# A change to a kernel

A Trainium2 kernel in raw Bass. Each change is traced through the code before it is run; then its result is given, and at the end why.

## The inputs

From the reference program:

~~~python
D_MODEL = 1024
BATCH = 1
SEQ = 1024
DEPTH = 1
DEC_BATCH = 1
DEC_SEQ = 256
PAST_LEN = 128
D_MIX = D_MODEL
D_CONV = D_MIX // 2
D_FOURIER = D_MIX - D_CONV
CONV_HEADS = 8
FOURIER_GROUPS = 8
FOURIER_GROUP_DIM = D_FOURIER // FOURIER_GROUPS
CONV_WIDTH = 3
CONV_PAD = (CONV_WIDTH - 1) // 2
D_IN = 3 * D_CONV + D_FOURIER
N_EXPERTS = 16
CAPACITY_FACTOR = 2
D_FF = 2816
EPS = 1e-6
kernel_name = "hybrid_conv_fourier_ec_encoder"
_drawn_inputs = setup_inputs
def setup_inputs(seed: int = 0) -> dict:
    key = jax.random.key(seed)
    ks = jax.random.split(key, 16)
    f32 = jnp.float32
    nrm = lambda k, shape, scale: jax.random.normal(k, shape, f32) * scale
    gain = lambda k, shape: 1.0 + 0.02 * jax.random.normal(k, shape, f32)
    return {
        "x_prompt": jax.random.normal(ks[0], (BATCH, SEQ, D_MODEL), f32),
        "x_sample": jax.random.normal(ks[1], (DEC_BATCH, DEC_SEQ, D_MODEL), f32),
        "norm_mix": gain(ks[2], (DEPTH, D_MODEL)),
        "w_in": nrm(ks[3], (DEPTH, D_MODEL, D_IN), D_MODEL ** -0.5),
        "conv_w": nrm(ks[4], (DEPTH, CONV_WIDTH, D_CONV), CONV_WIDTH ** -0.5),
        "g_conv": gain(ks[5], (DEPTH, D_CONV)),
        "g_fourier": gain(ks[6], (DEPTH, D_FOURIER)),
        "w_out": nrm(ks[7], (DEPTH, D_MIX, D_MODEL), D_MIX ** -0.5),
        "norm_ffn": gain(ks[8], (DEPTH, D_MODEL)),
        "w_router": nrm(ks[9], (DEPTH, D_MODEL, N_EXPERTS), D_MODEL ** -0.5),
        "w_gate": nrm(ks[10], (DEPTH, N_EXPERTS, D_MODEL, D_FF), D_MODEL ** -0.5),
        "w_up": nrm(ks[11], (DEPTH, N_EXPERTS, D_MODEL, D_FF), D_MODEL ** -0.5),
        "w_down": nrm(ks[12], (DEPTH, N_EXPERTS, D_FF, D_MODEL), D_FF ** -0.5),
        "norm_final": gain(ks[13], (D_MODEL,)),
    }
def setup_inputs(seed=0):
    import zlib
    import numpy as np
    out = dict(_drawn_inputs(seed))
    spreads = {}
    factors = {'g_conv': 4.461, 'g_fourier': 4.509, 'norm_ffn': 5.091, 'norm_final': 2.739}
    for name, (base, spread) in spreads.items():
        noise = np.random.default_rng([zlib.crc32(name.encode()), seed]).standard_normal(out[name].shape)
        drawn = base * np.exp(spread * noise) if base else spread * noise
        out[name] = __import__('jax').numpy.asarray(drawn.astype(out[name].dtype))
    for name, factor in factors.items():
        out[name] = (out[name] * factor).astype(out[name].dtype)
    return out
~~~

## The kernel

This version passes the check below. Parts that the changes do not touch are left out, as marked.

~~~python
from contextlib import ExitStack
import concourse.bass as bass
import numpy as np
from concourse import mybir
F32 = mybir.dt.float32
F32R = mybir.dt.float32r
U32 = mybir.dt.uint32
ALU = mybir.AluOpType
ACT = mybir.ActivationFunctionType
AX_X = mybir.AxisListType.X
P = 128
D = 1024
SEQ, DEC = 1024, 256
T = SEQ + DEC
TILES = T // P
DH = D // 2
GROUP = 64
KD = D // P
JH = DH // P
E = 16
# ... lines 21 to 23 left out
CAP, CAPS = 2 * SEQ // E, 2 * DEC // E
C = CAP + CAPS
# ... lines 26 to 38 left out
def build(nc, x, norm_mix, w_in, conv_w, g_conv, g_fourier, w_out, norm_ffn, w_router, w_gate, w_up, w_down,
          norm_final, dft_d, dft_s, out):
    acc = nc.dram_tensor("acc_dram", (T, D), F32).ap()
    xn_d = nc.dram_tensor("xn_dram", (T, D), F32).ap()
    x_t = x.rearrange("(t p) d -> t p d", p=P)
# ... lines 44 to 52 left out
    with ExitStack() as ctx:
        base = 16512
        def at(name, offset, shape, dt=F32):
            return nc.alloc_sbuf_tensor_at(name, shape, dt, offset=base + offset)
        def sem(name):
            return ctx.enter_context(nc.semaphore(name))
# ... lines 59 to 75 stand in the diff
        VW = T + 4
        uc = at("uc", 164 * KB, [P, T])
        v = at("v", 169 * KB, [P, VW])
        tc = at("tc", 175 * KB, [P, T + 2])
        qc = at("qc", 181 * KB, [P, T])
        sqc = at("sqc", 186 * KB, [P, T])
        woc_h = at("woc_h", 140 * KB, [P, JH, D], F32R)
        woc_l = at("woc_l", 156 * KB, [P, JH, D], F32R)
        tab_h = at("tab_h", 172 * KB, [P, HB, LARGE], F32R)
        tab_l = at("tab_l", 172 * KB + HB * LARGE * 4, [P, HB, LARGE], F32R)
        tsm = at("tsm", 100 * KB, [P, 2, SMALL], F32R)
        qf = at("qf", 103 * KB, [P, T])
        sqf = at("sqf", 108 * KB, [P, T])
# ... lines 89 to 98 stand in the diff
        sq2 = at("sq2", 72 * KB, [P, D])
        aff = at("aff", 76 * KB, [P, 3, TILES, E])
        A = at("A", 80 * KB, [48, SEQ])
# ... lines 102 to 109 left out
        xT = at("xT", 76 * KB, [P, KD, 2 * C], F32R)
        xg = at("xg", 86 * KB, [P, D])
        xgs = at("xgs", 90 * KB, [CAPS, D])
        yP = at("yP", 94 * KB, [P, D])
        yS = at("yS", 98 * KB, [CAPS, D])
        slo = at("slo", 102 * KB, [CAPS, D])
        yS2 = at("yS2", 106 * KB, [CAPS, D])
# ... lines 117 to 128 left out
        ident = at("ident", M1, [P, P])
# ... lines 130 to 133 left out
        eps = at("eps", M1 + 1312, [P, 1])
        rt2 = at("rt2", M1 + 1344, [P, 2])
        ss = at("ss", M1 + 672, [P, 4])
        rr = at("rr", M1 + 704, [P, 4])
        rn = at("rn", M1 + 736, [P, 2, TILES])
        rm = at("rm", M1 + 832, [P, 2, TILES])
        idxT = at("idxT", M1 + 928, [P, 48], U32)
        gateT = at("gateT", M1 + 1120, [P, 48])
        wr = at("wr", 77 * KB + 896, [P, KD, E])
# ... lines 143 to 151 left out
        def bank(b, n=1):
            return psf[:, b * 512:(b + n) * 512]
        const_in = sem("const_in")
        gffn_in = sem("gffn_in")
# ... lines 156 to 162 stand in the diff
        xs_ok = sem("xs_ok")
        xT_ps = sem("xT_ps")
        hTh_ok = sem("hTh_ok")
        hTl_ok = sem("hTl_ok")
        win_in = [sem(f"win_in{s}") for s in range(2)]
        winh_ok = sem("winh_ok")
        winl_ok = sem("winl_ok")
        u_done = sem("u_done")
        uc_ok = sem("uc_ok")
        pad_ok = sem("pad_ok")
        v_ok = sem("v_ok")
        t_ok = sem("t_ok")
        ty_ok = sem("ty_ok")
        y_ok = sem("y_ok")
        q_ok = sem("q_ok")
# ... lines 178 to 188 stand in the diff
        ds_done = sem("ds_done")
        qcp_ok = sem("qcp_ok")
        yf_ok = sem("yf_ok")
        qf_ok = sem("qf_ok")
# ... lines 193 to 198 left out
        ysl_ok = sem("ysl_ok")
        oc_done = sem("oc_done")
        of_done = sem("of_done")
        x1_ok = sem("x1_ok")
        x2_ok = sem("x2_ok")
# ... lines 204 to 206 left out
        xn_ok = sem("xn_ok")
        acc_out = [sem(f"acc_out{s}") for s in range(2)]
        xn_out = [sem(f"xn_out{s}") for s in range(2)]
        nT_ps = sem("nT_ps")
        nT_ok = sem("nT_ok")
        lg_ps = sem("lg_ps")
# ... lines 213 to 250 left out
        def three(eng, o, a_h, a_l, b_h, b_l, first, last):
            eng.matmul(o, a_h, b_h, start=first, stop=False, skip_group_check=True)
            eng.matmul(o, a_h, b_l, start=False, stop=False, skip_group_check=True)
            return eng.matmul(o, a_l, b_h, start=False, stop=last, skip_group_check=True)
        block = ctx.enter_context(nc.Block())
        @block.sync
        def _(sp):
            sp.dma_start(gmix[:, :], norm_mix[0].rearrange("(k p) -> p k", p=P), allow_slow_non_contiguous=True).then_inc(const_in, 16)
            sp.dma_start(gm2[:, 0:JH], g_conv[0].rearrange("(k p) -> p k", p=P), allow_slow_non_contiguous=True).then_inc(const_in, 16)
# ... lines 260 to 269 stand in the diff
                    sp.sem_inc(lone, 1)
                    sp.dma_start(win_raw[:, q % 2, :, :],
                                 win_v2[jj, :, :, (1, 2, 0)[q % 3], q // 3, :]).then_inc(win_in[q % 2], 16)
            for j in range(JH):
                sp.wait_ge(winl_ok, 12 + j + 1)
                sp.dma_start(win_raw[:, j % 2, :, :],
# ... lines 276 to 282 stand in the diff
            sp.wait_ge(ds_done, 3 * JH)
            sp.dma_start(gffn[:, :], norm_ffn.partition_broadcast(P)[:, 0, :]).then_inc(gffn_in, 16)
            sp.dma_start(wr[:, :, :], w_router[0].rearrange("(k p) e -> p k e", p=P)).then_inc(gffn_in, 16)
            for s in range(2):
                sp.dma_start(xr[:, s, :], x_t[s]).then_inc(r_in[s], 16)
            with sp.Fori(0, TILES // 2 - 1) as tb:
                for s in range(2):
                    sp.wait_ge(x2_ok, tb * 2 + s + 2)
                    sp.dma_start(acc_t[tb * 2 + s], xr[:, s, :]).then_inc(acc_out[s], 16)
                    sp.wait_ge(xn_ok, tb * 2 + s + 3)
                    sp.dma_start(xn_t[tb * 2 + s], xn[:, s, :]).then_inc(xn_out[s], 16)
                    sp.wait_ge(acc_out[s], tb * 16 + 32)
                    sp.dma_start(xr[:, s, :], x_t[tb * 2 + s + 2]).then_inc(r_in[s], 16)
            for s in range(2):
                t = TILES - 2 + s
                sp.wait_ge(x2_ok, t + 2)
                sp.dma_start(acc_t[t], xr[:, s, :]).then_inc(acc_out[s], 16)
                sp.wait_ge(xn_ok, t + 3)
                sp.dma_start(xn_t[t], xn[:, s, :]).then_inc(xn_out[s], 16)
            sp.wait_ge(of_done, TILES + 2)
            with sp.Fori(0, E) as e:
                for i in range(UNITS):
                    sp.wait_ge(sl_ok, e * UNITS + (i + 1))
                    if i < 2 * NC:
                        w = (gate_v, up_v)[i % 2]
                        src = w[e, :, :, (i // 2) * 2 * P:(i // 2 + 1) * 2 * P]
                        dst = raw[:, i % RAW, :].rearrange("p (k f) -> p k f", k=KD)
# ... lines 310 to 323 left out
                sp.wait_ge(fo_ok, t + 1)
                sp.dma_start(out_t[t], fo[:, t, :]).then_inc(f_out, 16)
# ... lines 326 to 333 stand in the diff
            pool.memset(ident[:, :], 0.0).then_inc(ident_ok, 1)
            pool.memset(ones[:, :], 1.0).then_inc(ident_ok, 1)
            pool.memset(eps[:, :], EPS).then_inc(ident_ok, 1)
            pool.wait_ge(ident_ok, 3)
            pool.affine_select(out=ident[:, :], in_=ident[:, :], compare_op=ALU.not_equal, fill=1.0, base=0,
# ... lines 339 to 342 left out
            pool.dma_start(dd[:, :, :], dft_d.rearrange("p (h n) -> p h n", h=2)).then_inc(dd_in, 16)
            with pool.Fori(0, JH) as j:
                pool.wait_ge(y_ok, j + 2)
                pool.tensor_tensor(sqc[:, :], yconv[:, j, :], yconv[:, j, :], ALU.mult).then_inc(qs_ok, 1)
                pool.wait_ge(qs_ok, j * 2 + 1)
                pool.tensor_tensor(qc[:, :], qc[:, :], sqc[:, :], ALU.add).then_inc(qs_ok, 1)
# ... lines 349 to 359 stand in the diff
            for j in range(JH):
                pool.wait_ge(yf_ok, 8 * (j + 1))
                pool.tensor_tensor(sqf[:, :], yfour[:, j, :], yfour[:, j, :], ALU.mult).then_inc(qfs_ok, 1)
                pool.wait_ge(qfs_ok, 2 * j + 2)
                pool.tensor_tensor(qf[:, :], qf[:, :], sqf[:, :], ALU.add).then_inc(qfs_ok, 1)
                pool.wait_ge(qfs_ok, 2 * j + 3)
            pool.sem_inc(qf_ok, 1)
            def gather(e, prior):
                if prior is not None:
                    pool.wait_ge(xg_ps, prior)
                pool.tensor_copy(gidx[:, 0:1], idxT[:, bass.ds(e, 1)]).then_inc(gi_ok, 1)
                pool.tensor_copy(gidx[:, 1:2], idxT[:, bass.ds(e + 32, 1)]).then_inc(gi_ok, 1)
                pool.wait_ge(gi_ok, e * 2 + 2)
                pool.sem_inc(lone, 1)
                pool.indirect_dma_start(xg[:, :], None, xn_d,
                                        bass.IndirectOffsetOnAxis(gidx[:, 0:1], 0)).then_inc(xg_in[0], 16)
                pool.indirect_dma_start(xgs[:, :], None, xn_d,
                                        bass.IndirectOffsetOnAxis(gidx[0:CAPS, 1:2], 0)).then_inc(xg_in[1], 16)
            def scatter(e, first=False):
# ... lines 379 to 388 left out
                pool.tensor_scalar(yS2[:, :], yS[:, :], cgate[0:CAPS, 1:2], None, ALU.mult).then_inc(yS2_ok, 1)
                pool.wait_ge(yP_ok, e + 1)
                pool.sem_inc(lone, 1)
                pool.indirect_dma_start(acc, bass.IndirectOffsetOnAxis(sidx[:, 0:1], 0), yP[:, :], None,
# ... lines 393 to 395 left out
                pool.indirect_dma_start(acc, bass.IndirectOffsetOnAxis(sidx[0:CAPS, 1:2], 0), yS2[:, :], None,
# ... lines 397 to 405 left out
            with pool.Fori(1, E - 1) as e:
                gather(e + 1, e + 1)
                scatter(e)
            scatter(E - 1)
# ... lines 410 to 426 stand in the diff
                act.wait_ge(u_done, n + 1)
                for k in range(KD):
                    last = act.activation(win_h[:, slot, k, :], win_raw[:, slot, k, :], ACT.Copy, scale=gmix[:, k:k + 1])
                last.then_inc(winh_ok, 1)
            win_hi(0, 0, 16)
            with act.Fori(0, 2) as jj:
                for q in range(6):
                    n, j = jj * 6 + q, jj * 2 + q // 3
                    win_hi(n + 1, (q + 1) % 2, jj * 48 + 16 * ((q + 1) // 2 + 1))
                    if q % 3 == 0:
                        act.wait_ge(u_done, n + 3)
                        act.wait_ge(v_ok, j + 1)
                        act.activation(uc[:, :], bank(3 * (q % 2), 3)[:, 0:T], ACT.Copy).then_inc(uc_ok, 1)
                    if q % 3 == 1:
                        act.wait_ge(v_ok, j + 2)
                        act.wait_ge(y_ok, j + 1)
                        act.activation(tc[:, :], v[:, 0:T + 2], ACT.Copy, scale=cw[:, 0, bass.ds(j, 1)]).then_inc(t_ok, 1)
            for j in range(JH):
# ... lines 445 to 447 left out
                act.wait_ge(u_done, n + 3)
                if j == 0:
                    act.wait_ge(v_ok, JH + 1)
                else:
                    act.wait_ge(ab_ok, 4 * j)
# ... lines 453 to 470 stand in the diff
                dst = woc_h if k < JH else wof_h
                act.activation(dst[:, k % JH, h * DH:(h + 1) * DH], wo_raw[:, n % 2, :], ACT.Copy,
                               scale=gm2[:, k:k + 1]).then_inc(woh_ok, 1)
            act.wait_ge(u_done, 2 + 16)
            act.wait_ge(nrm_ps, 1)
            for j in range(JH):
                for i, (b, o, w) in enumerate(((5, 0, HE), (7, HE, HO))):
                    act.wait_ge(ds_done, 3 * j + i + 1)
# ... lines 479 to 494 stand in the diff
                if after:
                    stage_hi(t + 1, 1 - s)
                if before:
                    act.wait_ge(nT_ps, t + 2)
                    act.wait_ge(lg_ps, t)
                    act.activation(xnT[:, :, :], bank(4, 2).rearrange("p (k t) -> p k t", k=KD), ACT.Copy).then_inc(nT_ok, 1)
                if before != "end":
                    act.wait_ge(x2_ok, t + 2)
# ... lines 503 to 512 stand in the diff
                rows(tb * 2 + 2, 0, True, True)
            rows(TILES - 1, 1, True, False)
            rows(TILES, 0, "end", False)
# ... lines 516 to 519 left out
            act.activation(A[0:E, :], ps[0:E, 0:2, :].rearrange("p b n -> p (b n)"), ACT.Copy).then_inc(rt_e, 1)
            act.activation(A[32:32 + E, 0:DEC], ps[0:E, 2, 0:DEC], ACT.Copy).then_inc(rt_e, 1)
            def split_hi(e, i):
                act.wait_ge(raw_in[i % RAW], e * (16 * UNITS // RAW) + 16 * (i // RAW + 1))
                if isinstance(e, int) and e == 0 and i < SPL:
# ... lines 525 to 527 left out
                act.activation(spl_h[:, i % SPL, :], raw[:, i % RAW, :], ACT.Copy).then_inc(sh_ok, 1)
            def gathered_hi(n):
                act.wait_ge(xg_ps, n)
                act.activation(xT[:, :, 0:C].rearrange("p (b k) c -> p b k c", b=4),
                               ps[:, 0:4, 0:2 * C].rearrange("p b (k c) -> p b k c", k=2), ACT.Copy).then_inc(xTh_ok, 1)
# ... lines 533 to 561 left out
            def expert(e, last):
                for i in range(1, UNITS + 1):
# ... lines 564 to 569 left out
                    elif not last:
# ... lines 571 to 579 left out
            with act.Fori(1, E - 1) as e:
                expert(e, False)
            expert(E - 1, True)
            for t in range(TILES):
                act.wait_ge(f_in[t], 16)
                act.activation(fsq[:, :], fx[:, t, :], ACT.Square, accum_out=fss[:, t:t + 1]).then_inc(fs_ok, 1)
                act.wait_ge(fs_ok, t + 1)
                act.activation(fss[:, TILES + t:TILES + t + 1], fss[:, t:t + 1], ACT.Sqrt, bias=eps[:, 0:1],
# ... lines 588 to 605 stand in the diff
                    last = dve.scalar_tensor_tensor(out=win_l[:, slot, k, :], in0=win_raw[:, slot, k, :],
                                                    scalar=gmix[:, k:k + 1], in1=win_h[:, slot, k, :].bitcast(F32),
                                                    op0=ALU.mult, op1=ALU.subtract)
                last.then_inc(winl_ok, 1)
# ... lines 610 to 612 left out
            with dve.Fori(0, 2) as jj:
                for q in range(6):
# ... lines 615 to 617 left out
                    if q % 3 == 1:
                        dve.wait_ge(u_done, n + 3)
                        dve.wait_ge(uc_ok, j + 1)
                        dve.tensor_tensor(v[:, 1:SEQ + 1], u[:, 0:SEQ], uc[:, 0:SEQ], ALU.mult)
                        dve.tensor_tensor(v[:, SEQ + 3:T + 3], u[:, SEQ:T], uc[:, SEQ:T], ALU.mult).then_inc(v_ok, 1)
                        dve.wait_ge(v_ok, j + 2)
                        dve.wait_ge(t_ok, j + 1)
                        for i in (1, 2):
                            dve.scalar_tensor_tensor(out=tc[:, :], in0=v[:, i:i + T + 2], scalar=cw[:, i, bass.ds(j, 1)],
                                                     in1=tc[:, :], op0=ALU.mult, op1=ALU.add).then_inc(ty_ok, 1)
                            dve.wait_ge(ty_ok, j * 2 + i)
                    if q % 3 == 2:
                        dve.wait_ge(u_done, n + 3)
                        dve.tensor_tensor(yconv[:, j, 0:SEQ], u[:, 0:SEQ], tc[:, 0:SEQ], ALU.mult)
                        dve.tensor_tensor(yconv[:, j, SEQ:T], u[:, SEQ:T], tc[:, SEQ + 2:T + 2], ALU.mult).then_inc(y_ok, 1)
            for j in range(JH):
                n = 12 + j
# ... lines 635 to 658 stand in the diff
                hi, lo = ((woc_h, woc_l) if k < JH else (wof_h, wof_l))
                cs = slice(h * DH, (h + 1) * DH)
                dve.scalar_tensor_tensor(out=lo[:, k % JH, cs], in0=wo_raw[:, n % 2, :], scalar=gm2[:, k:k + 1],
                                         in1=hi[:, k % JH, cs].bitcast(F32), op0=ALU.mult, op1=ALU.subtract).then_inc(wol_ok, 1)
            for j in range(JH):
                yp, ysm = yfour[:, j, 0:SEQ], yfour[:, j, SEQ:T]
                pairs = ((yp[:, 0:SEQ // 2 + 1:2], yp[:, SEQ - 2:SEQ // 2:-2], bank(4), 0, SEQ // 4 + 1, 1, SEQ // 4),
                         (yp[:, 1:SEQ // 2:2], yp[:, SEQ - 1:SEQ // 2:-2], bank(6), HE, SEQ // 4, 0, SEQ // 4))
                for i, (up_, down_, b, o, w, r0, r1) in enumerate(pairs):
# ... lines 668 to 674 stand in the diff
                H = DEC // 4
                dve.tensor_tensor(ysm[:, 0:DEC // 2 + 1:2], b[:, 0:H + 1], qcp[:, o:o + H + 1], ALU.subtract).then_inc(yf_ok, 1)
                dve.tensor_tensor(ysm[:, DEC - 2:DEC // 2:-2], b[:, 1:H], qcp[:, o + 1:o + H], ALU.add).then_inc(yf_ok, 1)
# ... lines 678 to 686 stand in the diff
                    hs = slice(JH * h, JH * (h + 1))
                    dve.tensor_tensor(ysl[:, s, hs, :], y[:, :, bass.ds(t * P, P)], ysh[:, s, hs, :].bitcast(F32),
                                      ALU.subtract).then_inc(ysl_ok, 1)
            def rows(t, s, before, after):
                if after:
                    stage_lo(t + 1, 1 - s)
                if before != "end":
                    slot_in = t * 8 + (16 - 8 * s)
                    dve.wait_ge(r_in[s], slot_in)
                    dve.wait_ge(oc_done, t + 1)
                    dve.scalar_tensor_tensor(out=xr[:, s, :], in0=bank(0, 2), scalar=rn[:, 0, bass.ds(t, 1)],
                                             in1=xr[:, s, :], op0=ALU.mult, op1=ALU.add).then_inc(x1_ok, 1)
                    dve.wait_ge(x1_ok, t + 2)
                    dve.wait_ge(of_done, t + 3)
                    dve.scalar_tensor_tensor(out=xr[:, s, :], in0=bank(2, 2), scalar=rn[:, 1, bass.ds(t, 1)],
                                             in1=xr[:, s, :], op0=ALU.mult, op1=ALU.add).then_inc(x2_ok, 1)
                    dve.wait_ge(x2_ok, t + 2)
                    dve.wait_ge(rt_ok, t + 1)
                    dve.reciprocal(rr[:, 2 + s:3 + s], rt2[:, s:s + 1]).then_inc(rr_ok, 1)
                    dve.wait_ge(rr_ok, t + 1)
                    dve.wait_ge(nT_ps, t + 1)
                    dve.wait_ge(xn_out[s], slot_in)
                    dve.scalar_tensor_tensor(out=xn[:, s, :], in0=xr[:, s, :], scalar=rr[:, 2 + s:3 + s],
                                             in1=gffn[:, :], op0=ALU.mult, op1=ALU.mult).then_inc(xn_ok, 1)
# ... lines 711 to 721 stand in the diff
                rows(tb * 2 + 2, 0, True, True)
            rows(TILES - 1, 1, True, False)
            rows(TILES, 0, "end", False)
# ... lines 725 to 727 left out
            dve.tensor_tensor(aff[:, 0, :, :], aff[:, 0, :, :], mx[:, :].unsqueeze(2).broadcast_to([P, TILES, E]),
                              ALU.subtract).then_inc(rt_d, 1)
# ... lines 730 to 732 left out
            dve.reciprocal(mx[:, :], sm[:, :]).then_inc(rt_d, 1)
            dve.wait_ge(rt_d, 4)
            dve.tensor_tensor(aff[:, 2, :, :], aff[:, 1, :, :], mx[:, :].unsqueeze(2).broadcast_to([P, TILES, E]),
                              ALU.mult).then_inc(rt_d, 1)
# ... lines 737 to 794 left out
            def expert(e, last):
                for i in range(1, UNITS + 1):
# ... lines 797 to 802 left out
                    elif not last:
# ... lines 804 to 812 left out
            with dve.Fori(1, E - 1) as e:
# ... lines 814 to 816 left out
            for t in range(TILES):
                dve.wait_ge(frt_ok, t + 1)
                dve.reciprocal(frr[:, t:t + 1], fss[:, TILES + t:TILES + t + 1]).then_inc(fr_ok, 1)
                dve.wait_ge(fr_ok, t + 1)
                dve.scalar_tensor_tensor(out=fo[:, t, :], in0=fx[:, t, :], scalar=frr[:, t:t + 1], in1=gfin[:, :],
                                         op0=ALU.mult, op1=ALU.mult).then_inc(fo_ok, 1)
# ... lines 823 to 835 stand in the diff
                    for i, (w, h) in enumerate(((win_h, hT_h), (win_h, hT_l), (win_l, hT_h))):
                        for t0 in range(0, T, 512):
                            t1 = min(t0 + 512, T)
# ... lines 839 to 845 stand in the diff
                    pe.wait_ge(winl_ok, n + 3)
                    if q % 3 == 0:
                        pe.wait_ge(v_ok, j + 1)
                    elif q % 3 == 1:
                        pe.wait_ge(y_ok, j + 1)
# ... lines 851 to 853 left out
            for j in range(JH):
                pe.wait_ge(winl_ok, 12 + j + 3)
                if j == 0:
                    pe.wait_ge(v_ok, JH + 1)
                elif j == 1:
                    pe.wait_ge(y_ok, JH + 1)
                else:
                    pe.wait_ge(ab_ok, 4 * (j - 1))
                project(j % 2)
            def norm_sums(q, col):
                for t in range(TILES):
                    last = pe.matmul(bank(7)[:, col + t:col + t + 1], q[:, t * P:(t + 1) * P], ones[:, 0:1],
                                     start=True, stop=True)
                last.then_inc(nrm_ps, 1)
# ... lines 868 to 884 stand in the diff
                    if j:
                        pe.wait_ge(yf_ok, 8 * (j - 1) + 2 * (i + 1))
# ... lines 887 to 896 stand in the diff
                    pe.wait_ge(yf_ok, 8 * j)
                for i in range(2):
# ... lines 899 to 912 stand in the diff
                    for n in range(2):
                        cs = slice(n * 512, (n + 1) * 512)
                        last = three(pe, bank(2 * h + n), ysh[:, s, JH * h + k, :], ysl[:, s, JH * h + k, :],
                                     wh[:, k, cs], wl[:, k, cs], k == 0, k == JH - 1)
# ... lines 917 to 931 stand in the diff
                    pe.wait_ge(nT_ok, t)
                    if not (isinstance(t, int) and t == 1):
                        pe.wait_ge(lg_ok, t - 1)
                    for k in range(KD):
# ... lines 936 to 943 stand in the diff
                    rows(tb * 2 + s, s, True)
            rows(TILES, 0, "end")
            pe.wait_ge(rt_d, 5)
            for t in range(TILES):
                last = pe.transpose(psf[0:E, t * P:(t + 1) * P], aff[:, 2, t, :], ident[:, :])
            last.then_inc(rt_p, 1)
            pe.wait_ge(rt_c, 2)
            pe.transpose(bank(3)[:, 0:48], vals[:, :], ident[0:48, 0:48])
            pe.transpose(bank(3)[:, 48:96], idxf[:, :], ident[0:48, 0:48]).then_inc(rt_p, 1)
            def gathered(n):
                pe.wait_ge(xg_in[0], n * 16)
                pe.wait_ge(xg_in[1], n * 16)
                for k in range(KD):
                    o = ps[:, k // 2, (k % 2) * C:(k % 2 + 1) * C]
                    pe.transpose(o[:, 0:CAP], xg[:, k * P:(k + 1) * P], ident[:, :])
                    last = pe.transpose(o[:, CAP:C], xgs[:, k * P:(k + 1) * P], ident[0:CAPS, 0:CAPS])
                last.then_inc(xg_ps, 1)
            def expert(e, last_expert):
                for i in range(UNITS):
# ... lines 963 to 969 left out
                    if i < 2 * NC:
# ... lines 971 to 975 left out
                        for b in range(2):
                            o = bank(2 * (i % 2) + b)
                            fs = slice(b * P, (b + 1) * P)
                            for k in range(KD):
                                pe.matmul(o[:, 0:2 * C], wh[:, k, fs], xT[:, k, :], start=(k == 0), stop=False,
                                          skip_group_check=True)
                                last = pe.matmul(o[:, C:2 * C], wl[:, k, fs], xT[:, k, 0:C], start=False,
                                                 stop=(k == KD - 1), skip_group_check=True)
                    else:
# ... lines 985 to 994 left out
                        for b in range(2):
# ... lines 996 to 998 left out
                            for n in range(2):
                                ds = slice(b * D + n * 512, b * D + (n + 1) * 512)
# ... lines 1001 to 1006 left out
                                last = pe.matmul(bank(6 + n), s_both, wl, start=False, stop=end, skip_group_check=True)
# ... lines 1008 to 1055 left out
~~~

## The check

Each version is built for the chip and then run in the instruction-level simulator with its race detector on. The run must end, and the outputs must be finite and agree with the reference within bounds. A version can fail by a data race, a semaphore race, a deadlock, NaN or inf, wrong values, a read of memory that it has not written, or a refusal by the build. The simulator fills memory that was never written with NaN and refuses most reads of bytes that still belong to an earlier tile.

## Change 1, to the kernel above

~~~diff
--- before.py
+++ after.py
@@ -59,17 +59,16 @@
         KB = 1024
         hT_h = at("hT_h", 0, [P, KD, T], F32R)
         hT_l = at("hT_l", 40 * KB, [P, KD, T], F32R)
-        Y_h = at("Y_h", 0, [P, TILES, D], F32R)
-        Y_l = at("Y_l", 40 * KB, [P, TILES, D], F32R)
+        Y_h = at("Y_h", 0, [P, JH, TILES, 2 * P], F32R)
+        Y_l = at("Y_l", 40 * KB, [P, JH, TILES, 2 * P], F32R)
         yconv = at("yconv", 80 * KB, [P, JH, T])
-        AB = at("AB", 100 * KB, [P, JH, T])
+        AB_h = at("AB_h", 100 * KB, [P, JH, T], F32R)
+        AB_l = at("AB_l", 120 * KB, [P, JH, T], F32R)
         yfour = at("yfour", 120 * KB, [P, JH, T])
-        xt = at("xt", 100 * KB, [P, 2, D])
-        xs = at("xs", 108 * KB, [P, 2, D])
-        sqj = at("sqj", 80 * KB, [P, D])
-        dd = at("dd", 120 * KB, [P, 2, 2 * P], F32R)
-        sth = at("sth", 122 * KB, [P, 2, JH, P], F32R)
-        stl = at("stl", 126 * KB, [P, 2, JH, P], F32R)
+        xt = at("xt", 80 * KB, [P, TILES, D])
+        xs = at("xs", 120 * KB, [P, 2, D])
+        sqj = at("sqj", 128 * KB, [P, D])
+        dd = at("dd", 204 * KB + 256, [P, 2, 2 * P], F32R)
         win_raw = at("win_raw", 140 * KB, [P, 2, KD, P])
         win_h = at("win_h", 148 * KB, [P, 2, KD, P], F32R)
         win_l = at("win_l", 156 * KB, [P, 2, KD, P], F32R)
@@ -89,10 +88,10 @@
         qcp = at("qcp", 113 * KB, [P, HE + HO + SE + SO])
         wo_raw = at("wo_raw", 116 * KB, [P, 2, DH])
         wof_h = at("wof_h", 0, [P, JH, D], F32R)
-        wof_l = at("wof_l", 16 * KB, [P, JH, D], F32R)
+        wof_l = at("wof_l", 40 * KB, [P, JH, D], F32R)
+        ysh = at("ysh", 16 * KB, [P, 2, KD, P], F32R)
+        ysl = at("ysl", 24 * KB, [P, 2, KD, P], F32R)
         xr = at("xr", 32 * KB, [P, 2, D])
-        ysh = at("ysh", 40 * KB, [P, 2, KD, P], F32R)
-        ysl = at("ysl", 48 * KB, [P, 2, KD, P], F32R)
         xn = at("xn", 56 * KB, [P, 2, D])
         xnT = at("xnT", 64 * KB, [P, KD, P])
         gffn = at("gffn", 68 * KB, [P, D])
@@ -156,7 +155,7 @@
         dd_in = sem("dd_in")
         tab_in = sem("tab_in")
         ident_ok = sem("ident_ok")
-        x_in = [sem(f"x_in{s}") for s in range(2)]
+        x_in = [sem(f"x_in{t}") for t in range(TILES)]
         x_sq = sem("x_sq")
         x_rt = sem("x_rt")
         x_r = sem("x_r")
@@ -178,11 +177,11 @@
         qs_ok = sem("qs_ok")
         tmp_ok = sem("tmp_ok")
         ab_ok = sem("ab_ok")
+        abh_ok = sem("abh_ok")
+        abl_ok = sem("abl_ok")
         nrm_ps = sem("nrm_ps")
         rn_a = sem("rn_a")
         rn_rt = sem("rn_rt")
-        st_h = sem("st_h")
-        st_l = sem("st_l")
         dd_done = sem("dd_done")
         Yh_ok = sem("Yh_ok")
         Yl_ok = sem("Yl_ok")
@@ -260,10 +259,8 @@
             sp.dma_start(gm2[:, JH:KD], g_fourier[0].rearrange("(k p) -> p k", p=P), allow_slow_non_contiguous=True).then_inc(const_in, 16)
             for i in range(3):
                 sp.dma_start(cw[:, i, :], conv_w[0, i].rearrange("(k p) -> p k", p=P), allow_slow_non_contiguous=True).then_inc(const_in, 16)
-            with sp.Fori(0, TILES // 2) as tb:
-                for s in range(2):
-                    sp.wait_ge(xs_ok, tb * 2 + s + 1)
-                    sp.dma_start(xt[:, s, :], x_t[tb * 2 + s]).then_inc(x_in[s], 16)
+            for t in range(TILES):
+                sp.dma_start(xt[:, t, :], x_t[t]).then_inc(x_in[t], 16)
             with sp.Fori(0, 2) as jj:
                 for q in range(6):
                     sp.wait_ge(winl_ok, jj * 6 + q + 1)
@@ -276,7 +273,7 @@
                              win_v[:, :, 3 * DH + P * j:3 * DH + P * (j + 1)]).then_inc(win_in[j % 2], 16)
             for n in range(2 * KD):
                 if n < 2:
-                    sp.wait_ge(st_l, TILES)
+                    sp.wait_ge(dd_done, TILES)
                 else:
                     sp.wait_ge(wol_ok, n - 1)
                 sp.dma_start(wo_raw[:, n % 2, :], wout_v[n // 2][:, (n % 2) * DH:(n % 2 + 1) * DH]).then_inc(wo_in[n % 2], 16)
@@ -326,8 +323,8 @@
             sp.wait_ge(f_out, 16 * TILES)
         @block.gpsimd
         def _(pool):
-            for s, n in ((xs_ok, 2), (hTl_ok, 2), (winl_ok, 2), (u_done, 2), (v_ok, 1), (y_ok, 1), (dd_done, 2),
-                         (Yl_ok, 2), (of_done, 2), (x1_ok, 1), (x2_ok, 1), (xn_ok, 2), (nT_ps, 2), (lg_ps, 1),
+            for s, n in ((winl_ok, 2), (u_done, 2), (v_ok, 1), (y_ok, 1),
+                         (of_done, 2), (x1_ok, 1), (x2_ok, 1), (xn_ok, 2), (nT_ps, 2), (lg_ps, 1),
                          (acc_out[0], 16), (acc_out[1], 16), (xn_out[0], 16), (xn_out[1], 16),
                          (sl_ok, RAW), (yS_ok, 1)):
                 pool.sem_inc(s, n)
@@ -349,11 +346,12 @@
                 pool.wait_ge(qs_ok, j * 2 + 2)
             pool.sem_inc(q_ok, 1)
             pool.wait_ge(u_done, 2 + 16)
+            pool.wait_ge(abl_ok, JH)
             pool.wait_ge(nrm_ps, 1)
             sv_ = dft_s.rearrange("h p n -> p h n")
             pool.dma_start(tab_h[:, :, :].rearrange("p b n -> p (b n)"), sv_[:, 0, 0:HB * LARGE]).then_inc(tab_in, 16)
             pool.dma_start(tab_l[:, :, :].rearrange("p b n -> p (b n)"), sv_[:, 1, 0:HB * LARGE]).then_inc(tab_in, 16)
-            pool.wait_ge(st_l, TILES)
+            pool.wait_ge(dd_done, TILES)
             pool.dma_start(tsm[:, :, :], sv_[:, :, HB * LARGE:]).then_inc(tab_in, 16)
             pool.memset(qf[:, :], 0.0).then_inc(qfs_ok, 1)
             pool.wait_ge(qfs_ok, 1)
@@ -410,17 +408,22 @@
         @block.scalar
         def _(act):
             act.wait_ge(ident_ok, 4)
-            with act.Fori(0, TILES // 2) as tb:
-                for s in range(2):
-                    act.wait_ge(x_in[s], tb * 16 + 16)
-                    act.wait_ge(xs_ok, tb * 2 + s + 1)
-                    act.activation(sqj[:, :], xt[:, s, :], ACT.Square, accum_out=ss[:, s:s + 1]).then_inc(x_sq, 1)
-                    act.wait_ge(x_sq, tb * 2 + s + 1)
-                    act.activation(rm[:, 0, s:s + 1], ss[:, s:s + 1], ACT.Sqrt, bias=eps[:, 0:1], scale=1.0 / D).then_inc(x_rt, 1)
-                for s in range(2):
-                    act.wait_ge(xT_ps, tb * 2 + s + 1)
-                    act.activation(hT_h[:, :, bass.ds(tb * (2 * P) + s * P, P)],
-                                   bank(2 * s, 2).rearrange("p (k t) -> p k t", k=KD), ACT.Copy).then_inc(hTh_ok, 1)
+            def square_x(t):
+                s = t % 2
+                act.wait_ge(x_in[t], 16)
+                if t >= 2:
+                    act.wait_ge(xs_ok, t - 1)
+                act.activation(sqj[:, :], xt[:, t, :], ACT.Square, accum_out=ss[:, s:s + 1]).then_inc(x_sq, 1)
+                act.wait_ge(x_sq, t + 1)
+                act.activation(rm[:, 0, s:s + 1], ss[:, s:s + 1], ACT.Sqrt, bias=eps[:, 0:1], scale=1.0 / D).then_inc(x_rt, 1)
+            square_x(0)
+            square_x(1)
+            for t in range(TILES):
+                if t + 2 < TILES:
+                    square_x(t + 2)
+                act.wait_ge(xT_ps, t + 1)
+                act.activation(hT_h[:, :, t * P:(t + 1) * P],
+                               bank(2 * (t % 2), 2).rearrange("p (k t) -> p k t", k=KD), ACT.Copy).then_inc(hTh_ok, 1)
             act.wait_ge(const_in, 96)
             def win_hi(n, slot, landed):
                 act.wait_ge(win_in[slot], landed)
@@ -453,18 +456,15 @@
                 u = bank(3 * (n % 2), 3)
                 act.activation(uc[:, 0:SEQ // 2], u[:, SEQ // 2:SEQ], ACT.Copy).then_inc(tmp_ok, 1)
                 act.activation(uc[:, SEQ // 2:SEQ // 2 + DEC // 2], u[:, SEQ + DEC // 2:T], ACT.Copy).then_inc(tmp_ok, 1)
+                act.wait_ge(ab_ok, 4 * (j + 1))
+                act.activation(AB_h[:, j, :], tc[:, 0:T], ACT.Copy).then_inc(abh_ok, 1)
             act.wait_ge(nrm_ps, 1)
             act.activation(rm[:, 0, :], bank(7)[:, 0:TILES], ACT.Sqrt, bias=eps[:, 0:1], scale=1.0 / DH).then_inc(rn_rt, 1)
-            act.wait_ge(ab_ok, 4 * JH)
-            with act.Fori(0, TILES // 2) as tb:
-                for s in range(2):
-                    t = tb * 2 + s
-                    act.wait_ge(dd_done, t + 1)
-                    act.activation(sth[:, s, :, :], AB[:, :, bass.ds(tb * (2 * P) + s * P, P)], ACT.Copy).then_inc(st_h, 1)
-                for s in range(2):
-                    t = tb * 2 + s
-                    act.wait_ge(dd_done, t + 3)
-                    act.activation(Y_h[:, t, :], bank(2 * s, 2), ACT.Copy).then_inc(Yh_ok, 1)
+            act.wait_ge(abl_ok, JH)
+            for t in range(TILES):
+                act.wait_ge(dd_done, t + 1)
+                act.activation(Y_h[:, :, t, :], bank(2 * (t % 2), 2).rearrange("p (j c) -> p j c", j=JH),
+                               ACT.Copy).then_inc(Yh_ok, 1)
             def wo_hi(n):
                 k, h = n // 2, n % 2
                 act.wait_ge(wo_in[n % 2], 16 * (n // 2 + 1))
@@ -479,16 +479,17 @@
                     if j:
                         act.wait_ge(yf_ok, 8 * (j - 1) + 2 * (i + 1))
                     act.activation(qcp[:, o:o + w], bank(b)[:, 0:w], ACT.Copy).then_inc(qcp_ok, 1)
-                    wo_hi(2 * j + i)
+                    wo_hi(4 * j + 2 * i)
+                    wo_hi(4 * j + 2 * i + 1)
                 act.wait_ge(ds_done, 3 * j + 3)
                 if j:
                     act.wait_ge(yf_ok, 8 * j)
                 act.activation(qcp[:, HE + HO:HE + HO + SE], bank(3)[:, SE:2 * SE], ACT.Copy).then_inc(qcp_ok, 1)
                 act.activation(qcp[:, HE + HO + SE:], bank(3)[:, 2 * SE + SO:SMALL], ACT.Copy).then_inc(qcp_ok, 1)
-            for n in range(2 * JH, 2 * KD):
-                wo_hi(n)
             def stage_hi(t, s):
                 act.wait_ge(of_done, t + 1)
+                if isinstance(t, int) and t == 0:
+                    act.wait_ge(ds_done, 3 * JH)
                 for h, y in enumerate((yconv, yfour)):
                     act.activation(ysh[:, s, JH * h:JH * (h + 1), :], y[:, :, bass.ds(t * P, P)], ACT.Copy).then_inc(ysh_ok, 1)
             def rows(t, s, before, after):
@@ -503,10 +504,10 @@
                     act.activation(sq2[:, :], xr[:, s, :], ACT.Square, accum_out=ss[:, 2 + s:3 + s]).then_inc(ss_ok, 1)
                     act.wait_ge(ss_ok, t + 1)
                     act.activation(rt2[:, s:s + 1], ss[:, 2 + s:3 + s], ACT.Sqrt, bias=eps[:, 0:1], scale=1.0 / D).then_inc(rt_ok, 1)
+            act.wait_ge(yf_ok, 8 * JH)
+            stage_hi(0, 0)
             act.wait_ge(nrm_ps, 2)
             act.activation(rm[:, 1, :], bank(7)[:, 16:16 + TILES], ACT.Sqrt, bias=eps[:, 0:1], scale=1.0 / DH).then_inc(rn_rt, 1)
-            act.wait_ge(yf_ok, 8 * JH)
-            stage_hi(0, 0)
             rows(0, 0, False, True)
             with act.Fori(0, TILES // 2 - 1) as tb:
                 rows(tb * 2 + 1, 1, True, True)
@@ -588,18 +589,22 @@
                                scale=1.0 / D).then_inc(frt_ok, 1)
         @block.vector
         def _(dve):
-            with dve.Fori(0, TILES // 2) as tb:
-                for s in range(2):
-                    dve.wait_ge(x_rt, tb * 2 + s + 1)
-                    dve.reciprocal(rr[:, s:s + 1], rm[:, 0, s:s + 1]).then_inc(x_r, 1)
-                    dve.wait_ge(x_r, tb * 2 + s + 1)
-                    dve.wait_ge(hTl_ok, tb * 2 + s + 1)
-                    dve.tensor_scalar(xs[:, s, :], xt[:, s, :], rr[:, s:s + 1], None, ALU.mult).then_inc(xs_ok, 1)
-                for s in range(2):
-                    dve.wait_ge(hTh_ok, tb * 2 + s + 1)
-                    hs = bass.ds(tb * (2 * P) + s * P, P)
-                    dve.tensor_tensor(hT_l[:, :, hs], bank(2 * s, 2).rearrange("p (k t) -> p k t", k=KD),
-                                      hT_h[:, :, hs].bitcast(F32), ALU.subtract).then_inc(hTl_ok, 1)
+            def scale_x(t):
+                s = t % 2
+                dve.wait_ge(x_rt, t + 1)
+                dve.reciprocal(rr[:, s:s + 1], rm[:, 0, s:s + 1]).then_inc(x_r, 1)
+                dve.wait_ge(x_r, t + 1)
+                if t >= 2:
+                    dve.wait_ge(xT_ps, t - 1)
+                dve.tensor_scalar(xs[:, s, :], xt[:, t, :], rr[:, s:s + 1], None, ALU.mult).then_inc(xs_ok, 1)
+            scale_x(0)
+            for t in range(TILES):
+                if t + 1 < TILES:
+                    scale_x(t + 1)
+                dve.wait_ge(hTh_ok, t + 1)
+                hs = slice(t * P, (t + 1) * P)
+                dve.tensor_tensor(hT_l[:, :, hs], bank(2 * (t % 2), 2).rearrange("p (k t) -> p k t", k=KD),
+                                  hT_h[:, :, hs].bitcast(F32), ALU.subtract).then_inc(hTl_ok, 1)
             def win_lo(n, slot):
                 dve.wait_ge(winh_ok, n + 1)
                 for k in range(KD):
@@ -635,24 +640,23 @@
                 if j < JH - 1:
                     win_lo(n + 1, (n + 1) % 2)
                 dve.wait_ge(tmp_ok, 2 * (j + 1))
+                if j == 0:
+                    dve.wait_ge(y_ok, JH + 1)
+                else:
+                    dve.wait_ge(abl_ok, j)
                 u = bank(3 * (n % 2), 3)
                 H1, H2 = SEQ // 2, DEC // 2
                 for o, u0, t0, w, op in ((0, 0, 0, H1, ALU.add), (H1, 0, 0, H1, ALU.subtract),
                                          (SEQ, SEQ, H1, H2, ALU.add), (SEQ + H2, SEQ, H1, H2, ALU.subtract)):
-                    dve.tensor_tensor(AB[:, j, o:o + w], u[:, u0:u0 + w], uc[:, t0:t0 + w], op).then_inc(ab_ok, 1)
+                    dve.tensor_tensor(tc[:, o:o + w], u[:, u0:u0 + w], uc[:, t0:t0 + w], op).then_inc(ab_ok, 1)
+                dve.wait_ge(abh_ok, j + 1)
+                dve.tensor_tensor(AB_l[:, j, :], tc[:, 0:T], AB_h[:, j, :].bitcast(F32), ALU.subtract).then_inc(abl_ok, 1)
             dve.wait_ge(rn_rt, 1)
             dve.reciprocal(rn[:, 0, :], rm[:, 0, :]).then_inc(rn_a, 1)
-            dve.wait_ge(ab_ok, 4 * JH)
-            with dve.Fori(0, TILES // 2) as tb:
-                for s in range(2):
-                    t = tb * 2 + s
-                    dve.wait_ge(st_h, t + 1)
-                    dve.tensor_tensor(stl[:, s, :, :], AB[:, :, bass.ds(tb * (2 * P) + s * P, P)],
-                                      sth[:, s, :, :].bitcast(F32), ALU.subtract).then_inc(st_l, 1)
-                for s in range(2):
-                    t = tb * 2 + s
-                    dve.wait_ge(Yh_ok, t + 1)
-                    dve.tensor_tensor(Y_l[:, t, :], bank(2 * s, 2), Y_h[:, t, :].bitcast(F32), ALU.subtract).then_inc(Yl_ok, 1)
+            for t in range(TILES):
+                dve.wait_ge(Yh_ok, t + 1)
+                dve.tensor_tensor(Y_l[:, :, t, :], bank(2 * (t % 2), 2).rearrange("p (j c) -> p j c", j=JH),
+                                  Y_h[:, :, t, :].bitcast(F32), ALU.subtract).then_inc(Yl_ok, 1)
             def wo_lo(n):
                 k, h = n // 2, n % 2
                 dve.wait_ge(woh_ok, n + 1)
@@ -668,7 +672,8 @@
                     dve.wait_ge(qcp_ok, 4 * j + i + 1)
                     dve.tensor_tensor(up_, b[:, 0:w], qcp[:, o:o + w], ALU.subtract).then_inc(yf_ok, 1)
                     dve.tensor_tensor(down_, b[:, r0:r1], qcp[:, o + r0:o + r1], ALU.add).then_inc(yf_ok, 1)
-                    wo_lo(2 * j + i)
+                    wo_lo(4 * j + 2 * i)
+                    wo_lo(4 * j + 2 * i + 1)
                 dve.wait_ge(qcp_ok, 4 * j + 4)
                 o = HE + HO
                 b = bank(3)
@@ -678,9 +683,6 @@
                 o, b = o + SE, b[:, 2 * SE:]
                 dve.tensor_tensor(ysm[:, 1:DEC // 2:2], b[:, 0:H], qcp[:, o:o + H], ALU.subtract).then_inc(yf_ok, 1)
                 dve.tensor_tensor(ysm[:, DEC - 1:DEC // 2:-2], b[:, 0:H], qcp[:, o:o + H], ALU.add).then_inc(yf_ok, 1)
-            dve.wait_ge(ds_done, 3 * JH)
-            for n in range(2 * JH, 2 * KD):
-                wo_lo(n)
             def stage_lo(t, s):
                 dve.wait_ge(ysh_ok, t * 2 + 2)
                 for h, y in enumerate((yconv, yfour)):
@@ -711,11 +713,11 @@
                 if before:
                     dve.wait_ge(lg_ps, t + 1)
                     dve.tensor_copy(aff[:, 0, bass.ds(t - 1, 1), :], bank(6)[:, 0:E]).then_inc(lg_ok, 1)
+            stage_lo(0, 0)
             dve.wait_ge(rn_rt, 2)
             dve.reciprocal(rn[:, 1, :], rm[:, 1, :]).then_inc(rn_a, 1)
             dve.wait_ge(rn_a, 2)
             dve.wait_ge(gffn_in, 32)
-            stage_lo(0, 0)
             rows(0, 0, False, True)
             with dve.Fori(0, TILES // 2 - 1) as tb:
                 rows(tb * 2 + 1, 1, True, True)
@@ -823,13 +825,13 @@
         @block.tensor
         def _(pe):
             pe.wait_ge(ident_ok, 4)
-            with pe.Fori(0, TILES // 2) as tb:
-                for s in range(2):
-                    pe.wait_ge(xs_ok, tb * 2 + s + 3)
-                    pe.wait_ge(hTl_ok, tb * 2 + s + 1)
-                    for k in range(KD):
-                        last = pe.transpose(bank(2 * s, 2)[:, k * P:(k + 1) * P], xs[:, s, k * P:(k + 1) * P], ident[:, :])
-                    last.then_inc(xT_ps, 1)
+            for t in range(TILES):
+                pe.wait_ge(xs_ok, t + 1)
+                if t >= 2:
+                    pe.wait_ge(hTl_ok, t - 1)
+                for k in range(KD):
+                    last = pe.transpose(bank(2 * (t % 2), 2)[:, k * P:(k + 1) * P], xs[:, t % 2, k * P:(k + 1) * P], ident[:, :])
+                last.then_inc(xT_ps, 1)
             def project(slot):
                 u = bank(3 * slot, 3)
                 for k in range(KD):
@@ -839,7 +841,7 @@
                             last = pe.matmul(u[:, t0:t1], w[:, slot, k, :], h[:, k, t0:t1],
                                              start=(k == 0 and i == 0), stop=(k == KD - 1 and i == 2), skip_group_check=True)
                 last.then_inc(u_done, 1)
-            pe.wait_ge(hTl_ok, TILES + 2)
+            pe.wait_ge(hTl_ok, TILES)
             with pe.Fori(0, 2) as jj:
                 for q in range(6):
                     n, j = jj * 6 + q, jj * 2 + q // 3
@@ -868,17 +870,17 @@
             pe.wait_ge(q_ok, 1)
             norm_sums(qc, 0)
             pe.wait_ge(dd_in, 16)
-            with pe.Fori(0, TILES // 2) as tb:
-                for s in range(2):
-                    t = tb * 2 + s
-                    pe.wait_ge(st_l, t + 1)
-                    pe.wait_ge(Yl_ok, t + 1)
-                    for j in range(JH):
-                        last = three(pe, bank(2 * s, 2)[:, j * 2 * P:(j + 1) * 2 * P], sth[:, s, j, :], stl[:, s, j, :],
-                                     dd[:, 0, :], dd[:, 1, :], True, True)
-                    last.then_inc(dd_done, 1)
+            pe.wait_ge(abl_ok, JH)
+            for t in range(TILES):
+                if t >= 2:
+                    pe.wait_ge(Yl_ok, t - 1)
+                ts = slice(t * P, (t + 1) * P)
+                for j in range(JH):
+                    last = three(pe, bank(2 * (t % 2), 2)[:, j * 2 * P:(j + 1) * 2 * P], AB_h[:, j, ts], AB_l[:, j, ts],
+                                 dd[:, 0, :], dd[:, 1, :], True, True)
+                last.then_inc(dd_done, 1)
             pe.wait_ge(tab_in, 48)
-            pe.wait_ge(Yl_ok, TILES + 2)
+            pe.wait_ge(Yl_ok, TILES)
             pe.wait_ge(rn_rt, 1)
             for j in range(JH):
                 for i in range(2):
@@ -887,10 +889,10 @@
                     for trig in range(2):
                         w = (HE, HO)[i]
                         o = i * 2 * HE + trig * w
-                        cs = slice(j * 2 * P + trig * P, j * 2 * P + (trig + 1) * P)
+                        cs = slice(trig * P, (trig + 1) * P)
                         for b in range(HB):
                             y = i * HB + b
-                            last = three(pe, bank(4 + 2 * i + trig)[:, 0:w], Y_h[:, y, cs], Y_l[:, y, cs],
+                            last = three(pe, bank(4 + 2 * i + trig)[:, 0:w], Y_h[:, j, y, cs], Y_l[:, j, y, cs],
                                          tab_h[:, b, o:o + w], tab_l[:, b, o:o + w], b == 0, b == HB - 1)
                     last.then_inc(ds_done, 1)
                 if j:
@@ -899,14 +901,11 @@
                     for trig in range(2):
                         w = (SE, SO)[i]
                         o = i * 2 * SE + trig * w
-                        cs = slice(j * 2 * P + trig * P, j * 2 * P + (trig + 1) * P)
+                        cs = slice(trig * P, (trig + 1) * P)
                         y = 2 * HB + i
-                        last = three(pe, bank(3)[:, o:o + w], Y_h[:, y, cs], Y_l[:, y, cs],
+                        last = three(pe, bank(3)[:, o:o + w], Y_h[:, j, y, cs], Y_l[:, j, y, cs],
                                      tsm[:, 0, o:o + w], tsm[:, 1, o:o + w], True, True)
                 last.then_inc(ds_done, 1)
-            pe.wait_ge(yf_ok, 8 * JH)
-            pe.wait_ge(qf_ok, 1)
-            norm_sums(qf, 16)
             def half(t, s, h, done):
                 wh, wl = ((woc_h, woc_l), (wof_h, wof_l))[h]
                 for k in range(JH):
@@ -917,15 +916,20 @@
                 last.then_inc(done, 1)
             def rows(t, s, before):
                 if before != "end":
-                    pe.wait_ge(ysl_ok, t * 2 + 2)
+                    pe.wait_ge(ysl_ok, t * 2 + 1)
                     pe.wait_ge(x1_ok, t + 1)
                     half(t, s, 0, oc_done)
+                if not before:
+                    pe.wait_ge(yf_ok, 8 * JH)
+                    pe.wait_ge(qf_ok, 1)
+                    norm_sums(qf, 16)
                 if before:
                     pe.wait_ge(xn_ok, t + 2)
                     for k in range(KD):
                         last = pe.transpose(bank(4, 2)[:, k * P:(k + 1) * P], xn[:, 1 - s, k * P:(k + 1) * P], ident[:, :])
                     last.then_inc(nT_ps, 1)
                 if before != "end":
+                    pe.wait_ge(ysl_ok, t * 2 + 2)
                     pe.wait_ge(x2_ok, t + 1)
                     half(t, s, 1, of_done)
                 if before:
@@ -936,8 +940,8 @@
                         last = pe.matmul(bank(6)[:, 0:E], xnT[:, k, :], wr[:, k, :], start=(k == 0), stop=(k == KD - 1))
                     last.then_inc(lg_ps, 1)
             pe.wait_ge(wol_ok, 2 * KD)
+            rows(0, 0, False)
             pe.wait_ge(gffn_in, 32)
-            rows(0, 0, False)
             rows(1, 1, True)
             with pe.Fori(1, TILES // 2) as tb:
                 for s in range(2):
~~~

### Trace

1. Hunks in order.
- Layout: `Y_h`/`Y_l` become [P, JH, TILES, 256]. `AB` splits into `AB_h` (100K) and `AB_l` (120K). `xt` holds ten tiles at 80K, `xs` is at 120K, `sqj` at 128K and `dd` at 204K+256. `sth`/`stl` go.
- `wof_l` moves to 40K, `ysh` to 16K, `ysl` to 24K.
- Semaphores: ten `x_in`; `abh_ok`, `abl_ok` added; `st_h`, `st_l` removed.
- sync: x loads unrolled; `wo_raw` gated by `dd_done`.
- gpsimd: initial increments of `xs_ok`, `hTl_ok`, `dd_done`, `Yl_ok` dropped; table load also waits `abl_ok`; `tsm` waits `dd_done`.
- scalar, vector, tensor: x stage skewed over banks 0-3; AB split through `tc`; W_out preparation folded into the Fourier loop; `norm_sums(qf, 16)` moved inside row 0; `stage_hi`/`stage_lo` moved earlier.

2. Sizes. `Y_h` is 4·10·256·4 = 40960 B, so 0-40K, and `Y_l` is 40-80K. `xt` is 10·1024·4 = 40K, so 80-120K. `xs` is 120-128K, `sqj` 128-132K. `AB_h` is 100-120K, `AB_l` 120-140K, and `yfour` shares 120-140K. `dd` is 2·256·4 = 2048 B and ends at 206K+256. With widths of 258 and 256 and four blocks, the two tables end at 172K + 32896 B = 204K+128, below `dd`. `M1` and some allocations are left out, so the upper neighbour of `dd` cannot be checked.

3. x stage: can a slot be overwritten early? t=0,1: ACT squares both, and DVE scales tile 0 after `x_rt` 1. t=2: `act.wait_ge(xs_ok, t - 1)` needs 1, so scale 0 has consumed `rm[:, 0, 0]`, and therefore `ss` slot 0 as well. `xs` slot 0 is rewritten after `xT_ps` 1. PE tile 2 rewrites banks 0-1 after `hTl_ok` 1; that subtraction itself waited on `hTh_ok` 1, so both readers are finished. `sqj` writes are separated by `act.wait_ge(x_sq, t + 1)`.

4. Does the skew close a cycle? At trip t ACT does square t+2, which needs scale t; DVE does scale t at trip t-1, ahead of its `hTh_ok` wait there. Scale t needs square t (ACT trip t-2) and `xT_ps` t-1 (PE tile t-2). Middle trip t=5: square 7 needs `xs_ok` 6, from DVE trip 4. Last trip t=9: no square; PE tile 9 needs `xs_ok` 10 and `hTl_ok` 8. Every edge points backwards. The projection waits `hTl_ok` 10, which matches the removed bonus of 2.

5. Are the x buffers dead when reused? `yconv` and `AB_h` land on `xt`, whose last readers are square 9 and scale 9. The projections wait for `hTl_ok` 10, reached after both. `AB_l` lands on `xs`, read last by PE transpose 9, which precedes every `u_done`.

6. The AB split through `tc`. At j=0 DVE waits `y_ok` 5 (one initial plus four), so the convolution's reads of `tc` are complete. Four writes raise `ab_ok` to 4; ACT waits `ab_ok, 4 * (j + 1)` and writes `AB_h`. DVE waits `abh_ok` 1 and writes `AB_l`. At j=1, `abl_ok` 1 and the earlier `abh_ok` 1 release `tc` from both readers. At j=3 the counts are 16, 4 and 4. PE's third projection waits `ab_ok` 4, so the bank triple of j=0 has been read by DVE, and by ACT through `tmp_ok`. The head of ACT's loop is left out; the printed waits form no cycle.

7. DFT along channels. PE waits `abl_ok` 4, then writes banks 0-3 alternately. Tile 2 waits `Yl_ok` 1, after ACT's copy and DVE's subtraction of tile 0. Both kept their order through `Yh_ok`. Each j owns 256 columns, so two groups share a bank. The Trainium skill's PSUM page says a `first_mm` clears the bank's bits, not its data, and harms only an open group; `three` finishes one j before the next starts. The copy's view "p (j c)" with c=256 matches `Y_h[:, :, t, :]`.

8. Reuse after that DFT. `wo_raw` (116-120K), `tsm`, and the `qf` memset wait `dd_done` 10, with no bonus left, so all `AB_h` reads are complete. The tables (172K up) cover the tail of `v`, `tc`, `qc` and `sqc`. The added `pool.wait_ge(abl_ok, JH)` releases `tc`, `nrm_ps` 1 releases `qc`, and `sqc` is the pool's own, closed by `qs_ok`. `yfour` writes follow `ds_done` 1 through `qcp_ok`; PE finishes in program order, so `AB_l` is unread by then. `Yl_ok` 10 clears bank 3 for the small transform.

9. Does `wof_h`/`wof_l` overwrite live Y data? The index n = 4j+2i(+1) gives k = 2j+i. At j=0,1 k is 0..3, going to `woc` at 140-172K, over `win_raw`, `win_h` and `win_l`, finished by `u_done` 18, and over `uc` and the head of `v`, whose last reads are covered by ACT's wait for `abl_ok` 4. At j=2 k is 4,5: `wof_h` bytes 0-8K, inside `Y_h[:, 0]` (0-10K). ACT has waited `ds_done` 7, and j=0 finished at 3. At j=3 k is 6,7: bytes 8-16K, within j=0 and j=1 (10-20K); `ds_done` 10 is above 6. `wof_l` mirrors this at 40K, gated through `woh_ok`. The removed DVE wait for `ds_done` 12 is therefore unnecessary. n reaches 15, once each.

10. W_out deadlock? Load n waits `wol_ok` n-1, that is `wo_lo(n-2)`. `wo_hi(2)` at j=0, i=1 needs `wo_lo(0)`, issued by DVE at i=0 after `qcp_ok` 1. `wo_hi(4)` needs `wo_lo(2)`, issued at j=0, i=1. The last load needs `wo_lo(13)`. PE's `yf_ok` waits concern subtractions that sit before the matching `wo_lo`. No cycle closes.

11. Row buffers. `ysh` 16-24K and `ysl` 24-32K cover `Y_h` for j=1,2,3; `stage_hi(0, 0)` waits `ds_done` 12 and `yf_ok` 32. `xr` (32-40K) and `gffn` (68-72K) also load only after `ds_done` 12.

12. Row 0 ordering. PE waits `wol_ok` 16, then `ysl_ok` 1, supplied by `stage_lo(0, 0)`, now ahead of DVE's `rn_rt` 2 wait. Half 0 writes banks 0-1, then `yf_ok` 32 and `qf_ok` 1 precede `norm_sums` into bank 7. ACT takes `nrm_ps` 2 after its `stage_hi`, and DVE gets `rn_rt` 2. Half 1 needs `ysl_ok` 2 and the initial `x2_ok`. For later t, `ysl_ok` 2t+1 covers exactly the first half of the slot; reuse goes through `of_done`, `ysh_ok` and then DVE. `before` is False only for row 0, so `norm_sums(qf, 16)` runs once. `gffn_in` still precedes the first router matmul in `rows(1, 1, True)`.

13. Weighing. No printed line leaves a buffer, a bank or a count open. The riskiest new access is the `wof` write over `Y_h`/`Y_l` while later j are still read; the j-major layout and `act.wait_ge(ds_done, 3 * j + i + 1)` close it. The leftover doubt is the unseen neighbour of `dd`. The forecast is that it passes.

Verdict before the run: it passes the check (chance of passing: 85 in 100).

### Result

The version passed the check.

## Why change 1 passed

A near version failed with a data race:

~~~text
RaceCondition: Single-core race (core 0)
WRITE(tab_h_71) without proper synchronization with prior op READ(tc_66) which is DVE instruction #197, but this WRITE is only synchronized with DVE instructions through #192. The current op is SDMA packets on SWDGE queue 0 (qPoolDynamic) engines 0,1,2,3,4,5,6,7,8,9,10,11,12,13,14,15 (#1 on engine 0).
Prior Instruction I-2381 : DVE TensorTensor wait:S[abh_ok]>=3 out=[dt.float32r@AB_l_55_set+2560:[[5120, 128], [1, 1280]]] in=[dt.float32@tc_66_set:[[1282, 128], [1, 1280]], dt.float32@AB_h_54_set+2560:[[5120, 128], [1, 1280]]] op=AluOpType.subtract  update:S[abl_ok]++1
[cut]
~~~

From that version to this one:

~~~diff
--- before.py
+++ after.py
@@ -347,4 +347,5 @@
             pool.sem_inc(q_ok, 1)
             pool.wait_ge(u_done, 2 + 16)
+            pool.wait_ge(abl_ok, JH)
             pool.wait_ge(nrm_ps, 1)
             sv_ = dft_s.rearrange("h p n -> p h n")
~~~

The place that could most easily break is the table load on the Pool queue. `tab_h` starts at 172 KB and runs up over `tc` (175 KB), `qc` and `sqc`. Change 1 gives `tc` a new late life: DVE writes the sums into `tc[:, o:o + w]`, ACT copies them to `AB_h`, and DVE reads `tc[:, 0:T]` once more to form `AB_l`, raising `abl_ok`. The old waits, `pool.wait_ge(u_done, 2 + 16)` and `pool.wait_ge(nrm_ps, 1)`, follow PE's projections and norm sums; neither follows DVE's last subtractions.

`pool.wait_ge(abl_ok, JH)` closes that gap: `abl_ok` rises once per j, so 4 means that all four reads of `tc` have completed.

The near version lacks only this line. Its message names a WRITE of `tab_h` by the Pool queue's DMA against a READ of `tc` by the DVE subtract that waits `abh_ok` 3, writes `AB_l` at element 2560 (2·1280, so j = 2) and raises `abl_ok`. The write was ordered with DVE only through #192, while the read is #197. The rule, from the code and the message, is that a DMA overwriting a buffer must be ordered after its last reader.

On a chip. No chip run of this version is shown, and a pass in the simulator leaves that open.

The trace in hindsight. The forecast was right. Step 8 decided it: "The added `pool.wait_ge(abl_ok, JH)` releases `tc`" is exactly what the near version lacked. Step 13 ranked the `wof` write over `Y_h`/`Y_l` as riskiest; that access is closed as step 9 says (at j = 2 ACT has met `ds_done` 7, at j = 3 `ds_done` 10). Step 4's counts recompute, and so do step 2's table end (32896 B) and step 10's last load needing `wo_lo(13)`. One sentence of step 10 is too wide: `pe.wait_ge(yf_ok, 8 * j)` also needs the `ysm` writes of trip j-1, which DVE issues after both of that trip's `wo_lo` pairs, not before them; those `wo_lo` calls need only loads and copies of trip j-1 or earlier, so the conclusion that no cycle closes stands. Step 2's doubt about the neighbour of `dd` rested on left-out lines; the passing run met no fault there. Step 6 likewise left the head of ACT's loop unseen.

To carry over. When a change gives an existing scratch buffer a later reader, look for every DMA that reuses its bytes under another name, and check that its queue waits on a count that follows that reader's completion.
